# A change to a kernel

A Trainium2 kernel in raw Bass. Each change is traced through the code before it is run; then its result is given, and at the end why.

## The inputs

From the reference program:

~~~python
D_MODEL = 1024
BATCH = 1
SEQ = 256
DEPTH = 2
N_MIXERS = 2
N_REC_LAYERS = (DEPTH + 1) // 2
N_ATT_LAYERS = DEPTH // 2
EPS = 1e-6
D_RNN = D_MODEL
RG_BLOCKS = 4
RG_BW = D_RNN // RG_BLOCKS
CONV_W = 4
RG_C = 8.0
H_ATT = 16
D_QK = 64
D_V = 64
D_LAT = 128
H_IDX = 8
D_IDX = 64
TOPK_MAX = 256
Q_BLOCK = 128
ATT_SCALE = D_QK ** -0.5
IDX_W_SCALE = (H_IDX ** -0.5) * (D_IDX ** -0.5)
ATT_IN_SPLITS = [H_ATT * D_QK,
                 H_ATT * D_QK + D_LAT,
                 H_ATT * D_QK + D_LAT + H_IDX * D_IDX,
                 H_ATT * D_QK + D_LAT + H_IDX * D_IDX + D_IDX]
ATT_IN_DIM = ATT_IN_SPLITS[-1] + H_IDX
NUM_BUCKETS = 32
MAX_DISTANCE = 128
MAX_EXACT = NUM_BUCKETS // 2
D_FF = 4 * D_MODEL
DEPTH_2 = 1
GRID_W = 64
CTX_LEN = 256
D_BRANCH = D_MODEL // 2
NA_HEAD_DIM = 64
NA_HEADS = D_BRANCH // NA_HEAD_DIM
WIN_ROWS = 8
WIN_COLS = 16
Q_COLS = 16
BAND_COLS = min(Q_COLS + WIN_COLS, GRID_W)
SHORT_CONV_W = 3
CONF_CONV_W = 31
N_BRANCH = 3
NEG_INF = -1e30
def setup_inputs(seed=0):
    out = dict(first_inputs(seed))
    for name, value in second_inputs(seed + 1).items():
        if name != "x":
            out[name + "_2"] = value
    return out
def setup_inputs(seed=0):
    import zlib
    import numpy as np
    out = dict(_drawn_inputs(seed))
    spreads = {}
    factors = {'rec_b_a': 8.0,
     'rec_b_x': 8.0,
     'att_kv_norm_g': 7.488,
     'ctx_2': 2.742,
     'q_norm_g_2': 8.0,
     'k_norm_g_2': 8.0,
     'rpb_2': 52.912,
     'conv_conf_b_2': 8.0,
     'ln_conf_g_2': 5.851,
     'ln_conf_b_2': 25.811}
    for name, (base, spread) in spreads.items():
        noise = np.random.default_rng([zlib.crc32(name.encode()), seed]).standard_normal(out[name].shape)
        drawn = base * np.exp(spread * noise) if base else spread * noise
        out[name] = __import__('jax').numpy.asarray(drawn.astype(out[name].dtype))
    for name, factor in factors.items():
        out[name] = (out[name] * factor).astype(out[name].dtype)
    return out
~~~

## The kernel

This version passes the check below. Parts that the changes do not touch are left out, as marked.

~~~python
from contextlib import ExitStack
import numpy as np
import concourse.bass as bass
from concourse import mybir
F32 = mybir.dt.float32
F32R = mybir.dt.float32r
ACT = mybir.ActivationFunctionType
ALU = mybir.AluOpType
P = 128
S = 256
D = 1024
DT = D // P
# ... lines 13 to 27 left out
DB = 512
BT = DB // P
# ... lines 30 to 32 left out
CC_W = 31
# ... lines 34 to 38 left out
STAGES = [("xr", 2), ("gate", 4), ("up0", 16), ("down0", 16),
          ("lat", 3), ("q", 4), ("ukuv", 1), ("att_out", 4), ("up1", 16), ("down1", 16),
          ("ck", 2), ("cv", 2), ("k", 2), ("q2", 2), ("v", 2), ("ca", 2), ("cg", 2), ("za", 2), ("cz", 2),
          ("bb", 2), ("bc", 2), ("bv", 2), ("bz", 2), ("gates", 12), ("out_a", 2), ("out_b", 2), ("out_c", 2),
          ("w_o2", 4)]
U0 = {}
_u = 0
for _n, _c in STAGES:
    U0[_n] = _u
    _u += _c
UNITS = _u
NUNITS = dict(STAGES)
PLAIN = [("xr_first", 2), ("w_ax0", 1), ("w_ax1", 1), ("rec_out", 4)]
N0 = {}
_u = 0
for _n, _c in PLAIN:
    N0[_n] = 2 * _u
    _u += _c
# ... lines 57 to 70 stand in the diff
C0 = {}
_u = 0
for _n, _c in COLS:
    C0[_n] = _u
    _u += _c
NCOLS = _u
CC_TAPS = {"za": 7, "cz": 8, "bb": 6, "bc": 6, "bv": 6, "bz": 8}
ADA_ORDER = [16, 17, 18, 19, 20, 21, 0, 1, 2, 3, 4, 5, 22, 23, 6, 7, 8, 9, 10, 11, 12, 13, 14, 15]
ADA_M = 3 * DT
ADA_DOWN = [[14, 15], [16, 17], [18], [19], [20], [21], [22], [23]]
class Chain:
# ... lines 82 to 87 left out
    def wait(self, n=None):
        self.eng.wait_ge(self.sem, self.n if n is None else n)
    def link(self, ins):
        self(ins)
        self.wait()
# ... lines 93 to 106 left out
def build(nc, w, plain_w, ada_w, x_in, ctx_in, cond_in, cols_in, wi_in, relb_in, rpb_in, c_ident, c_caus, c_oh, c_grp, c_grpT, c_col,
          rel_scratch, out):
    with ExitStack() as ctx:
        def sb(name, shape, dt=F32, scope=ctx):
            return scope.enter_context(nc.sbuf_tensor(name, shape, dt))
        def sem(name):
            return ctx.enter_context(nc.semaphore(name))
# ... lines 114 to 117 left out
        xh = sb("xh", [P, 12, S], F32R)
        xl = sb("xl", [P, 12, S], F32R)
# ... lines 120 to 128 left out
        ada = sb("ada", [P, ADA_M, 2])
# ... lines 130 to 134 left out
        gfs = sb("gfs", [P, DT])
        gf2 = sb("gf2", [P, DT])
        h5_sq, h5_acc, h5_rt, h5_r = (ada_prod[:, i * S:(i + 1) * S] for i in range(4))
# ... lines 138 to 140 left out
        hch = sb("hch", [P, DT, S], F32R)
        hcl = sb("hcl", [P, DT, S], F32R)
        with ExitStack() as room5:
            with ExitStack() as room:
                q2 = sb("q2", [P, BT, S], F32, room)
                kk = sb("kk", [P, BT, 2 * S], F32, room)
                bl = sb("bl", [P, 2, 2, 2 * S], F32, room)
            gt = sb("gt", [P, 3 * DT, S], F32, room5)
# ... lines 149 to 160 left out
            za = sb("za", [P, BT, S], F32, room5)
            bb = sb("bb", [P, BT, S], F32, room5)
            bc = sb("bc", [P, BT, S], F32, room5)
            cvp = sb("cvp", [P, BT, S + 2], F32, room5)
            bz = sb("bz", [P, BT, S], F32, room5)
            ca = sb("ca", [P, BT, S], F32, room5)
            cg = sb("cg", [P, BT, S], F32, room5)
            up = sb("up", [P, BT, S + CC_W - 1], F32, room5)
            cu = sb("cu", [P, BT, S], F32, room5)
            cz = sb("cz", [P, BT, S], F32, room5)
# ... lines 171 to 220 left out
        bank = [ctx.enter_context(nc.psum_tensor(f"bank{i}", [P, 512], F32)) for i in range(8)]
# ... lines 222 to 238 left out
        S_ = {n: sem(n) for n in names}
# ... lines 240 to 244 left out
        def col(name, i=0, n=1):
            return cols[:, C0[name] + i:C0[name] + i + n]
        def wide(ap, n=2):
            return ap.unsqueeze(1).to_broadcast([P, n, S])
        def two(b):
            return b[:, :].rearrange("p (a n) -> p a n", a=2)
        def x5(t):
            return (bb if t < BT else bc)[:, t % BT]
# ... lines 253 to 256 left out
        KV_BANK = (2, 3, 0, 1)
# ... lines 258 to 300 left out
        def _(pool):
            ch = Chain(pool, S_["pool_chain"])
            G = nc.gpsimd
            G.memset(ones[:], 1.0).then_inc(S_["ones_ready"], 1)
            G.memset(eps[:], EPS).then_inc(S_["ones_ready"], 1)
            G.memset(eps2[:], EPS * EPS).then_inc(S_["ones_ready"], 1)
            G.memset(xr[:, :, 0:CONV_W - 1], 0.0).then_inc(S_["borders_ready"], 1)
# ... lines 308 to 326 left out
            def add_squares(src, t, dst, last):
                ch.link(G.tensor_tensor(t, src, src, ALU.mult))
                ins = G.tensor_tensor(dst, dst, t, ALU.add)
# ... lines 330 to 340 left out
            def squares_by_tile(k, f0, before=None, after=None):
                zero_acc(k)
                for m in range(DT):
                    if before:
                        before(m)
                    pool.wait_ge(S_["bank_emptied"], f0 + m + 1)
# ... lines 347 to 357 left out
            for h in range(2):
                for n in (2 * h, 2 * h + 1):
                    t2 = slice(2 * n, 2 * n + 2)
                    pool.wait_ge(S_["rg_bank_read"], 8 * h + 4 + 2 * (n % 2) + 2)
                    G.tensor_tensor(iu[:, t2], iu[:, t2], xc[:, t2], ALU.mult).then_inc(S_["ixc_ready"], 1)
                for n in (2 * h, 2 * h + 1):
                    t2 = slice(2 * n, 2 * n + 2)
                    pool.wait_ge(S_["decay_ready"], 2 * n + 2)
                    G.tensor_tensor(a2[:, t2], ra[:, t2], ra[:, t2], ALU.mult).then_inc(S_["a2_ready"], 1)
            squares_by_pair(x, 1, lambda j: pool.wait_ge(S_["bank_emptied"], F0["rec_out"] + j + 1),
                            after=lambda j: load_ada(2 + j))
            def mlp_squares(name):
                u0, f0 = U0["up" + name], F0["up" + name]
                def square(q, r):
                    pool.wait_ge(S_["bank_emptied"], q * 4 + (r + 1 - u0 + f0))
                    G.tensor_tensor(sqb[:, r % 2], tq[:, r % 2], tq[:, r % 2], ALU.mult).then_inc(S_["h_square"], 1)
# ... lines 374 to 376 left out
            pool.wait_ge(S_["chunk_used"], 2 * U0["up0"])
# ... lines 378 to 391 left out
            def add_ctx_squares(m):
                if m < 4:
                    pool.wait_ge(S_["ctx_squared"], 2 * m + 2)
                    if m:
                        ins = G.tensor_tensor(R[:, 0], R[:, 0], rctx[:], ALU.add).then_inc(S_["ctx_added"], 1)
                        pool.wait_ge(S_["ctx_added"], 2 * m)
                    ins = G.tensor_tensor(R[:, 0], R[:, 0], sqt[:, 1], ALU.add)
# ... lines 399 to 403 left out
            pool.wait_ge(S_["bank_emptied"], F0["lat"] + 1)
            G.tensor_tensor(csq[:], ci[:, 0], ci[:, 0], ALU.mult).then_inc(S_["c_square"], 1)
            squares_by_pair(x, 4, lambda j: pool.wait_ge(S_["bank_emptied"], F0["att_out"] + j + 1))
            mlp_squares("1")
            def scale_ctx(m):
                if m == 0:
                    pool.wait_ge(S_["rstd_ready"], 3)
                G.tensor_tensor(cx[:, m], cx[:, m], rctx[:], ALU.mult).then_inc(S_["ctx_scaled"], 1)
            squares_by_tile(5, F0["down1"], scale_ctx)
            pool.wait_ge(S_["ctx_modulated"], DT)
            pool.wait_ge(S_["ctx_lo"], DT)
            for dst, src in ((colm[:], c_col), (grp[:], c_grp), (grpT[:], c_grpT)):
                pool.dma_start(dst, src).then_inc(S_["consts5_loaded"], 16)
# ... lines 417 to 425 left out
            def mask_bias(h):
                pool.wait_ge(s_bl[h % 2], 64 * (h // 2 + 1))
                G.tensor_tensor(bl[:, h % 2, :, 0:S], bl[:, h % 2, :, 0:S], wide(colm[:]), ALU.add)\
                    .then_inc(S_["bias2_ready"], 1)
            G.memset(bl[:, :, :, S:2 * S], 0.0).then_inc(S_["borders5_ready"], 1)
            load_bias(0)
            load_bias(1)
            G.memset(cvp[:, :, 0:1], 0.0).then_inc(S_["borders5_ready"], 1)
# ... lines 434 to 441 stand in the diff
            mask_bias(1)
            for h in range(2, H2):
                load_bias(h)
# ... lines 445 to 456 stand in the diff
            def acc3(dst, slot, off, rh, rlo, start, stop):
                hi, lo = whi[:, slot, off:off + P], wlo[:, slot, off:off + P]
                mmul(dst, hi, rh, start=start, stop=False)
                mmul(dst, hi, rlo, start=False, stop=False)
                return mmul(dst, lo, rh, start=False, stop=stop)
            def chunk_ready(q, r, c):
                pe.wait_ge(S_["w_lo_ready"], q * 8 + 2 * r + c + 1)
            def emptied(n, s="bank_emptied"):
                if not (isinstance(n, int) and n < 2):
                    pe.wait_ge(S_[s], n - 1)
            def gemm(u0, n, f0, rhs, parity=None, banks=(0, 1), s="bank_emptied", first_wait=None, free=None):
                def unit(q, r):
                    par = (r - u0 + f0) % 2
                    b = bank[banks[par]]
                    if free is not None:
                        free(q * 4 + r - u0)
                    else:
                        emptied(q * 4 + (r - u0 + f0), s)
                    for c in range(2):
                        chunk_ready(q, r, c)
                        for k in range(DT):
                            if first_wait is not None and c == 0 and isinstance(q, int) and q * 4 + r == u0:
                                first_wait(k)
                            mm = acc3(b[:, c * S:(c + 1) * S], (2 * r + c) % 4, k * P, *rhs(k), k == 0, k == DT - 1)
                        mm.then_inc(S_["chunk_used"], 1)
                quads(pe, u0, u0 + n, unit)
# ... lines 483 to 488 stand in the diff
                return hch[:, k], hcl[:, k]
            def ctx_square_sum():
                pe.wait_ge(S_["ctx_added"], 7)
                pe.wait_ge(S_["root_ready"], 2)
                mmul(TURN[:, 0:S], ones[:], R[:, 0], start=True, stop=True).then_inc(S_["sum_in_psum"], 1)
            def square_sum(k):
# ... lines 495 to 499 left out
            def plain_gemm(name, unit, f, rhs, first_wait=None):
                b = bank[f % 2]
                if f >= 2:
                    pe.wait_ge(S_["bank_emptied"], f - 1)
                for c in range(2):
                    n = N0[name] + 2 * unit + c
                    pe.wait_ge(s_plain[n % NR], 16 * (n // NR + 1))
                    for k in range(DT):
                        if first_wait is not None and c == 0:
                            first_wait(k)
# ... lines 510 to 533 left out
            mmul(bank[4][0:H1, 0:RLEN], relb[:], reloh[:], start=True, stop=True).then_inc(S_["rel_psum"], 1)
            gemm(U0["xr"], 1, F0["xr"] + 2, xs, first_wait=lambda k: pe.wait_ge(S_["x_lo_ready"], k + 1))
# ... lines 536 to 544 left out
            def mlp(name, i, ks):
                base = (8, 24)[i]
                stage("up" + name, xs, n=1, first_wait=lambda k: pe.wait_ge(S_["x_lo_ready"], base + k + 1))
                square_sum(ks)
                stage("up" + name, xs, skip=1)
                u0, f0 = U0["down" + name], F0["down" + name]
                def unit(q, r):
# ... lines 552 to 554 left out
                    if half == 0:
                        pe.wait_ge(S_["bank_emptied"], q * 2 + ((r - u0) // 2 + f0 - 1))
                    for c in range(2):
# ... lines 558 to 563 left out
                        mm.then_inc(S_["chunk_used"], 1)
# ... lines 565 to 571 left out
            stage("lat", xs, n=1, first_wait=lambda k: pe.wait_ge(S_["x_lo_ready"], 16 + k + 1))
# ... lines 573 to 591 left out
            pe.wait_ge(S_["bank_emptied"], F0["lat"] + 3)
# ... lines 593 to 607 left out
            for n in range(DT):
                if n == 4:
                    pe.wait_ge(S_["bank_emptied"], F0["q"] + 4)
# ... lines 611 to 614 left out
            mm.then_inc(S_["chunk_used"], 1)
            chunk_ready(0, 0, 2 * u + 1)
            sl = (2 * u + 1) % 4
            for b in range(QB):
                for hf in range(2):
                    pe.wait_ge(S_["kv_emptied"], 2 * b + hf + 1)
                    dst = bank[KV_BANK[2 * b + hf]][:, :]
# ... lines 622 to 628 left out
            mm.then_inc(S_["chunk_used"], 1)
# ... lines 630 to 651 left out
            def outs(g):
# ... lines 653 to 656 left out
                for i in range(nt):
                    for kb in range(nk // P):
                        for e in range(2):
                            j, f0 = (2 * i + e) * (nk // P) + kb, (t0 + i) * P + 64 * e
                            mm = mmul(OUTS[g % 2][64 * e:64 * e + 64, i * P:(i + 1) * P], V[:, kb, f0:f0 + 64],
# ... lines 662 to 668 left out
                    pe.wait_ge(S_["kv_emptied"], 8)
                if g < NG:
                    logits(g)
                if 2 <= g < NG + 2:
                    turn(pt, 3, "probs_ready", "turned_copied", "probs_turned", g - 2)
                if g >= 3:
                    outs(g - 3)
# ... lines 676 to 690 stand in the diff
                    for i in range(2):
                        k = 4 * unit + 2 * c + i
                        wh, wl = whi[:, sl, i * 512:(i + 1) * 512], wlo[:, sl, i * 512:(i + 1) * 512]
                        for b in range(QB):
                            tok = slice(b * P, (b + 1) * P)
                            dst = bank[(f0 + b) % 2][:, :]
                            mmul(dst, rh[:, k, tok], wh, start=k == 0, stop=False)
# ... lines 698 to 715 stand in the diff
                    rows = slice(32 * t, 32 * t + 32)
                    mm = mmul(bank[2 + t][:, (1 - s) * S:(2 - s) * S], grpT[rows, s], rqi[rows], start=True, stop=True)
            mm.then_inc(S_["qk_spread"], 1)
            stage("ca", xs, n=1)
            pe.wait_ge(S_["qk_normed"], 4)
            for t in range(BT):
                rows = slice(32 * t, 32 * t + 32)
                mm = mmul(bank[2 + t][:, 0:S], grpT[rows, 2], rqi[rows], start=True, stop=True)
# ... lines 724 to 752 left out
            def with_attention(name, first=0):
                for i in range(first, NUNITS[name]):
                    if name in G0:
                        gemm(U0[name] + i, 1, G0[name] + i, xs, banks=(2, 3), s="act_bank_emptied")
                    else:
                        stage(name, xs, skip=i, n=1)
                    attend(U0[name] + i)
# ... lines 760 to 766 stand in the diff
            pe.wait_ge(S_["conf_conv"], BT)
# ... lines 768 to 780 stand in the diff
                    emptied(F0[name] + j)
                    C = 2 * U0[name] + j
                    chunk_ready(0, 0, C)
                    for m in range(2):
                        for k in range(BT):
                            mm = acc3(bank[(F0[name] + j) % 2][:, m * S:(m + 1) * S], C % 4, (m * BT + k) * P,
                                      xh[:, YS[i] + k], xl[:, YS[i] + k], k == 0, k == BT - 1)
                    mm.then_inc(S_["chunk_used"], 1)
            def free_out(j):
                if j < 2:
                    pe.wait_ge(S_["bank_emptied"], F0["w_o2"] + j - 1)
                else:
                    pe.wait_ge(S_["out_ready"], 2 * (j - 1))
            for j in range(4):
                gemm(U0["w_o2"] + j, 1, F0["w_o2"] + j, hcs, free=lambda _, j=j: free_out(j),
                     first_wait=(lambda k: pe.wait_ge(S_["merged_lo"], k // 2 + 1)) if j == 0 else None)
        @block.scalar
        def _(act):
            A = nc.scalar.activation
            ch = Chain(act, S_["act_chain"])
            def split_chunk(q, c):
                sl = c % 4
                if not (isinstance(q, int) and 8 * q + c < 4):
                    act.wait_ge(S_["chunk_used"], q * 8 + (c - 3))
                act.wait_ge(s_raw[sl], q * 32 + 16 * (c // 4 + 1))
                A(whi[:, sl], raw[:, sl], ACT.Copy).then_inc(S_["w_hi_ready"], 1)
# ... lines 807 to 816 left out
            def x_hi(t, g):
                A(xh[:, t], x[:, t], ACT.Copy, scale=col(g, t)).then_inc(S_["x_hi_ready"], 1)
            def root(k):
# ... lines 820 to 822 left out
                A(rt[:], TURN[:, 0:S], ACT.Sqrt, bias=eps[:], scale=1.0 / D).then_inc(S_["root_ready"], 1)
# ... lines 824 to 827 left out
            for t in range(DT):
                act.wait_ge(s_x[t // 2], 16)
                A(gate[:, t], x[:, t], ACT.Copy, scale=col("g_mix0", t)).then_inc(S_["xg_ready"], 1)
# ... lines 831 to 835 left out
            A(lamt[:, 2], lamt[:, 1], ACT.Ln, bias=ones[:, 0:1]).then_inc(S_["lam_parts"], 1)
            A(lamt[:, 3], col("lam", 0, 8), ACT.Relu, scale=-1.0).then_inc(S_["lam_parts"], 1)
            root(0)
            split(0, 1)
            def gelu(j):
                act.wait_ge(S_["bank_emptied"], F0["gate"] + j + 1)
                A(gate[:, 2 * j:2 * j + 2], gate[:, 2 * j:2 * j + 2], ACT.Gelu_apprx_tanh).then_inc(S_["gate_ready"], 1)
            def sigmoids(h):
                for i, (dst, b) in enumerate(((ra, "b_a"), (iu, "b_x"))):
                    act.wait_ge(S_["plain_used"], N0[f"w_ax{h}"] + i + 1)
                    for e in range(4):
                        t = 4 * h + e
                        A(dst[:, t], bank[2 + 2 * i + e // 2][:, (e % 2) * S:(e % 2 + 1) * S], ACT.Sigmoid,
                          bias=col(b, t)).then_inc(S_["rg_bank_read"], 1)
# ... lines 850 to 854 left out
            def decays(h):
                ch.wait()
                for t in range(4 * h, 4 * h + 4):
                    A(ra[:, t], ra[:, t], ACT.Exp, scale=lamt[:, 5, t:t + 1]).then_inc(S_["decay_ready"], 1)
# ... lines 859 to 862 left out
            A(cond[:], cond[:], ACT.Silu).then_inc(S_["cond_ready"], 1)
# ... lines 864 to 881 left out
            for j in range(4):
                act.wait_ge(S_["bank_emptied"], F0["rec_out"] + j + 1)
# ... lines 884 to 892 left out
            def mlp(name, k, g_next, base):
                u0, f0 = U0["up" + name], F0["up" + name]
                def unit(q, r):
# ... lines 896 to 900 left out
                    act.wait_ge(S_["bank_emptied"], q * 4 + (r + 1 - u0 + f0))
# ... lines 902 to 904 left out
                for m in range(DT):
# ... lines 906 to 912 left out
                    act.wait_ge(S_["bank_emptied"], F0["down" + name] + m + 1)
                    if g_next:
                        x_hi(m, g_next)
                    if name == "1":
                        act.wait_ge(S_["ctx_modulated"], m + 1)
                        A(hch[:, m], cx[:, m], ACT.Copy).then_inc(S_["ctx_hi"], 1)
            mlp("0", 1, "g_mix1", 0)
            act.wait_ge(S_["wi_loaded"], 16)
            A(wihl[:, :, 0:H_IDX], wiw[:], ACT.Copy).then_inc(S_["wi_hi"], 1)
# ... lines 922 to 924 left out
            A(identr[:], ident[:], ACT.Copy).then_inc(S_["identr_ready"], 1)
# ... lines 926 to 928 left out
            A(crt[:], TURN[:, 0:S], ACT.Sqrt, bias=eps[:], scale=1.0 / LAT).then_inc(S_["c_root"], 1)
            for g in range(8):
# ... lines 931 to 937 left out
                if g == 1:
                    act.wait_ge(S_["c_normed"], 1)
                    A(cnh[:], cn[:], ACT.Copy).then_inc(S_["c_hi"], 1)
            ahead(U0["ukuv"])
            for j in range(4):
                if j < 3:
                    act.wait_ge(S_["k_full"], j + 1)
                else:
                    act.wait_ge(S_["chunk_used"], 2 * U0["ukuv"] + 1)
                c = KV_BANK[j]
                A(kT[:, 2 * c:2 * c + 2], two(bank[c]), ACT.Copy).then_inc(S_["kv_emptied"], 1)
            for j in range(4):
                if j < 3:
                    act.wait_ge(S_["v_full"], j + 1)
                else:
                    act.wait_ge(S_["chunk_used"], 2 * U0["ukuv"] + 2)
                A(V[:, j // 2, (j % 2) * 512:(j % 2 + 1) * 512], bank[KV_BANK[j]][:, :], ACT.Copy).then_inc(S_["kv_emptied"], 1)
# ... lines 955 to 966 left out
            def copy_turned(g):
# ... lines 968 to 970 left out
                A(pT[:, g % 2], TURN[:, :], ACT.Copy).then_inc(S_["turned_copied"], 1)
            for g in range(NG + 3):
# ... lines 973 to 976 left out
                if g >= 3:
# ... lines 978 to 980 left out
                    A(hch[:, t0:t0 + nt, b * P:(b + 1) * P], o.rearrange("p (a n) -> p a n", n=P), ACT.Copy).then_inc(S_["outs_hi"], 1)
            for j in range(4):
                ahead(U0["att_out"] + j)
                act.wait_ge(S_["bank_emptied"], F0["att_out"] + j + 1)
                x_hi(2 * j, "g_mlp1")
                x_hi(2 * j + 1, "g_mlp1")
            mlp("1", 4, None, 0)
            ahead(U0["ck"])
            act.wait_ge(S_["h5_sum"], 1)
            A(h5_rt, OUTB[:, 0:S], ACT.Sqrt, bias=eps2[:], scale=1.0 / D).then_inc(S_["h5_root"], 1)
# ... lines 991 to 1000 stand in the diff
            ahead(U0["cv"] + 1)
            for t in range(5, DT):
                h5_hi(t)
            for name in ("k", "q2"):
                for i in range(2):
                    ahead(U0[name] + i)
            ahead(U0["v"])
            act.wait_ge(S_["qk_sums"], 1)
            A(rq, OUTB[:, 0:S], ACT.Sqrt, bias=eps[:], scale=1.0 / 64).then_inc(S_["qk_root"], 1)
            ahead(U0["v"] + 1)
            ahead(U0["ca"])
# ... lines 1012 to 1019 left out
            def copy_turned2(g):
# ... lines 1021 to 1023 left out
                A(pT2[:, g % 2], TURN[:, :], ACT.Copy).then_inc(S_["turned2_copied"], 1)
            def copy_out2(p):
                t, b = p // 2, p % 2
                act.wait_ge(S_["outs2_full"], p + 1)
                A(oT[:, t, b * P:(b + 1) * P], OUTB[:, 0:P], ACT.Copy).then_inc(S_["outs2_copied"], 1)
# ... lines 1029 to 1037 left out
            def empty(name, i, dst, fn):
                act.wait_ge(S_["chunk_used"], 2 * (U0[name] + i) + 2)
                A(dst[:, 2 * i:2 * i + 2], two(bank[2 + (G0[name] + i) % 2]), fn).then_inc(S_["act_bank_emptied"], 1)
# ... lines 1041 to 1043 left out
            for name in ("cg", "za", "cz", "bb", "bc", "bv", "bz"):
                for i in range(2):
                    ahead(U0[name] + i)
                    if name in dsts:
                        empty(name, i, *dsts[name])
                    attend(U0[name] + i)
            for i in range(5):
                ahead(U0["gates"] + i)
                if i:
                    empty("gates", i, gt, ACT.Sigmoid)
                attend(U0["gates"] + i)
                if i == 0:
                    act.wait_ge(S_["logits2_full"], NG2)
                    empty("gates", i, gt, ACT.Sigmoid)
            def ys_hi(i):
                act.wait_ge(S_[("ya_ready", "yb_ready", "yc_ready")[i]], 1)
                A(xh[:, YS[i]:YS[i] + 4], (oT, bb, cu)[i][:], ACT.Copy).then_inc(S_["ys_hi"], 1)
            for i in range(5, 12):
# ... lines 1062 to 1072 stand in the diff
            ys_hi(1)
            for name in ("out_a", "out_b", "out_c"):
                for j in range(2):
# ... lines 1076 to 1086 stand in the diff
            for j in range(3):
                ahead(U0["w_o2"] + j)
        @block.vector
        def _(dve):
            V_ = nc.vector
            ch = Chain(dve, S_["dve_chain"])
            def split_chunk(q, c):
                sl = c % 4
                dve.wait_ge(S_["w_hi_ready"], q * 8 + (c + 1))
                V_.tensor_tensor(wlo[:, sl], raw[:, sl], whi[:, sl].bitcast(F32), ALU.subtract)\
# ... lines 1097 to 1111 left out
            def rstd(k, dst):
                dve.wait_ge(S_["root_ready"], k + 1)
                V_.reciprocal(dst, rt[:]).then_inc(S_["rstd_ready"], 1)
                dve.wait_ge(S_["rstd_ready"], k + 1)
            def full(u, c=1):
                dve.wait_ge(S_["chunk_used"], 2 * u + c + 1)
            def emptied(ins):
                ins.then_inc(S_["bank_emptied"], 1)
# ... lines 1120 to 1132 left out
            ch.link(V_.tensor_tensor(lamt[:, 1], lamt[:, 2], lamt[:, 3], ALU.add))
            V_.tensor_scalar(lamt[:, 4], lamt[:, 1], RG_C, None, ALU.mult).then_inc(S_["lam_ready"], 1)
            V_.tensor_scalar(lamt[:, 5], lamt[:, 1], -RG_C, None, ALU.mult).then_inc(S_["lam_ready"], 1)
            def conv(j):
                for k in range(CONV_W):
                    for t in (2 * j, 2 * j + 1):
                        wk = col("conv_w", k * DT + t)
                        if k == 0:
                            ins = V_.tensor_scalar(xc[:, t], xr[:, t, 0:S], wk, col("conv_b", t), ALU.mult, ALU.add)
                        else:
                            ins = V_.scalar_tensor_tensor(xc[:, t], xr[:, t, k:k + S], wk, xc[:, t], ALU.mult, ALU.add)
                        if k == CONV_W - 1:
                            ins.then_inc(S_["conv_ready"], 1)
                        else:
                            ch(ins)
                            if t % 2:
# ... lines 1149 to 1155 stand in the diff
            def one_minus_a2(n):
                t2 = slice(2 * n, 2 * n + 2)
                dve.wait_ge(S_["a2_ready"], n + 1)
                V_.scalar_tensor_tensor(tv[:, t2], a2[:, t2], 1.0, tv[:, t2], ALU.add, ALU.mult)\
                    .then_inc(S_["one_minus_a2"], 1)
            def scan(n):
                t2 = slice(2 * n, 2 * n + 2)
                dve.wait_ge(S_["rg_scale"], n + 1)
                dve.wait_ge(S_["ixc_ready"], n + 1)
                ch.link(V_.tensor_tensor(iu[:, t2], iu[:, t2], a2[:, t2], ALU.mult))
                for t in (2 * n, 2 * n + 1):
                    ch(V_.tensor_tensor_scan(tv[:, t], ra[:, t], iu[:, t], 0.0, ALU.mult, ALU.add))
# ... lines 1168 to 1172 left out
            def empty_xr(j):
# ... lines 1174 to 1180 left out
                dve.wait_ge(S_["bank_emptied"], j + 1)
# ... lines 1182 to 1187 left out
            V_.tensor_copy(relt[:], bank[4][0:H1, 0:RLEN]).then_inc(S_["rel_table"], 1)
# ... lines 1189 to 1249 left out
            def mlp(name, i, k, g_next, base):
                u0, f0 = U0["up" + name], F0["up" + name]
# ... lines 1252 to 1257 left out
                def unit(q, r):
# ... lines 1259 to 1263 left out
                    dve.wait_ge(S_["chunk_used"], q * 8 + (2 * r + 2))
# ... lines 1265 to 1272 left out
                for m in range(DT):
# ... lines 1274 to 1295 left out
                    if name == "1":
                        dve.wait_ge(S_["bank_emptied"], F0["down1"] + m + 1)
# ... lines 1298 to 1329 left out
            def scores(g):
                b, n = (0, P) if g < 4 else (1, S)
                dst = score[:, 0:P] if b == 0 else score[:, P:P + S]
                dve.wait_ge(S_["dots_relu"], g + 1)
                for i in range(2):
                    h = 2 * (2 * (g % 4 // 2) + i) + g % 2
                    prev = (caus[:, 0:P] if b == 0 else caus[:, P:P + S]) if h == 0 else dst
                    ins = V_.scalar_tensor_tensor(dst, rl[:, g % 2, i * n:(i + 1) * n], wi[:, b, h:h + 1], prev,
# ... lines 1338 to 1343 left out
            def topk(b, i0, i1):
                dst = score[:, 0:P] if b == 0 else score[:, P:P + S]
# ... lines 1346 to 1350 left out
                if i1 == TOPK // 8:
                    ch.link(V_.tensor_scalar(am, dst, 0.5 * TAKEN, MASKED, ALU.is_gt, ALU.mult))
                    V_.tensor_tensor(am, am.bitcast(F32), cs, ALU.add).then_inc(S_["mask_ready"], 1)
            dve.wait_ge(S_["caus_loaded"], 16)
            for j in range(4):
# ... lines 1356 to 1360 left out
                if j == 1:
                    dve.wait_ge(S_["c_hi"], 1)
                    V_.tensor_tensor(cnl[:], cn[:], cnh[:].bitcast(F32), ALU.subtract).then_inc(S_["c_lo"], 1)
# ... lines 1364 to 1391 left out
            def outs_lo(g):
# ... lines 1393 to 1396 left out
                ins = V_.tensor_tensor(hcl[:, t, tok], o.rearrange("p (a n) -> p a n", n=P),
# ... lines 1398 to 1408 left out
            for j in range(4):
                ahead(U0["att_out"] + j)
                add_to_x("att_out", j, x[:, 2 * j:2 * j + 2])
                x_lo(2 * j, "g_mlp1", 24 + 2 * j + 1)
                x_lo(2 * j + 1, "g_mlp1", 24 + 2 * j + 2)
            def ctx_lo(m):
                dve.wait_ge(S_["ctx_hi"], m + 1)
                V_.tensor_tensor(hcl[:, m], cx[:, m], hch[:, m].bitcast(F32), ALU.subtract).then_inc(S_["ctx_lo"], 1)
            def norm_squares(m):
                dst = h5_sq if m else h5_acc
                ins = V_.scalar_tensor_tensor(dst, x[:, m], gf2[:, m:m + 1], x[:, m], ALU.mult, ALU.mult)
                if m:
                    ch.link(ins)
                    dve.wait_ge(S_["h5_squares"], m)
                    ins = V_.tensor_tensor(h5_acc, h5_acc, h5_sq, ALU.add)
                ins.then_inc(S_["h5_squares"], 1)
            ch.link(V_.tensor_tensor(gfs[:], gs[:, :, 0], col("g_final", 0, DT), ALU.mult))
            ch.link(V_.tensor_tensor(gf2[:], col("g_final", 0, DT), col("g_final", 0, DT), ALU.mult))
# ... lines 1427 to 1449 stand in the diff
            h5_lo(DT - 1)
            ahead(U0["cv"] + 1)
            def copy_values(name, a):
                full(U0[name] + 1)
                for b in range(QB):
                    emptied(V_.tensor_copy(vv[:, a + b], bank[(F0[name] + b) % 2][:, :]))
# ... lines 1456 to 1465 stand in the diff
            ahead(U0["v"] + 1)
            copy_values("v", 0)
            ahead(U0["ca"])
            dve.wait_ge(S_["qk_spread"], 1)
            for t in range(BT):
                V_.scalar_tensor_tensor(kk[:, t], kk[:, t], col("k_g"), bank[2 + t][:, :], ALU.mult, ALU.mult)\
                    .then_inc(S_["qk_normed"], 1)
            copy_out("ca", 0, ca[:, 0:2])
            dve.wait_ge(S_["qk_spread"], 2)
            for t in range(BT):
                V_.scalar_tensor_tensor(q2[:, t], q2[:, t], qg8[:], bank[2 + t][:, 0:S], ALU.mult, ALU.mult)\
# ... lines 1477 to 1498 left out
            taps = [(k, t) for k in range(CC_W) for t in range(BT)]
            marks = {}
            def conf_taps(n):
                for _ in range(min(n, len(taps))):
                    k, t = taps.pop(0)
                    wk = col("conf_w", k * BT + t)
                    if t in marks:
                        ch.wait(marks[t])
                    if k == 0:
                        ins = V_.tensor_scalar(cu[:, t], up[:, t, 0:S], wk, col("conf_b", t), ALU.mult, ALU.add)
                    else:
                        ins = V_.scalar_tensor_tensor(cu[:, t], up[:, t, k:k + S], wk, cu[:, t], ALU.mult, ALU.add)
                    if k == CC_W - 1:
                        ins.then_inc(S_["conf_conv"], 1)
                    else:
                        marks[t] = ch(ins)
# ... lines 1515 to 1517 left out
            for name in ("cg", "za", "cz", "bb", "bc", "bv", "bz"):
                for i in range(2):
# ... lines 1520 to 1526 left out
                    if name == "bv":
                        full(u)
                        if i == 0:
                            dve.wait_ge(S_["borders5_ready"], 5)
                            dve.wait_ge(S_["bank_emptied"], F0["bc"] + 2)
                        emptied(V_.tensor_tensor(cvp[:, t2, 1:S + 1], bc[:, t2], two(bank[(F0[name] + i) % 2]), ALU.mult))
                    attend(u)
                    if name == "za" and i == 0:
                        dve.wait_ge(S_["act_bank_emptied"], G0["cg"] + 2)
                        dve.wait_ge(S_["bank_emptied"], F0["ca"] + 2)
# ... lines 1537 to 1541 left out
            def short_conv():
                dve.wait_ge(S_["bank_emptied"], F0["bv"] + 2)
                for k in range(SC_W):
                    for t in range(BT):
                        wk = col("short_w", k * BT + t)
                        if k == 0:
                            ch(V_.tensor_scalar(bc[:, t], cvp[:, t, 0:S], wk, None, ALU.mult))
                            continue
                        ins = V_.scalar_tensor_tensor(bc[:, t], cvp[:, t, k:k + S], wk, bc[:, t], ALU.mult, ALU.add)
                        if k == SC_W - 1:
                            ins.then_inc(S_["short_conv"], 1)
                        else:
                            ch(ins)
                    if k < SC_W - 1:
                        ch.wait()
            def ys_lo(i):
                dve.wait_ge(S_[("ya_ready", "yb_ready", "yc_ready")[i]], 1)
                dve.wait_ge(S_["ys_hi"], i + 1)
                t = slice(YS[i], YS[i] + 4)
                V_.tensor_tensor(xl[:, t], (oT, bb, cu)[i][:], xh[:, t].bitcast(F32), ALU.subtract).then_inc(S_["ys_lo"], 1)
            for i in range(12):
# ... lines 1563 to 1589 stand in the diff
                V_.tensor_tensor(hcl[:, 2 * j:2 * j + 2], merged[:, 2 * j:2 * j + 2],
                                 hch[:, 2 * j:2 * j + 2].bitcast(F32), ALU.subtract).then_inc(S_["merged_lo"], 1)
            for i, name in enumerate(("out_a", "out_b", "out_c")):
# ... lines 1593 to 1601 stand in the diff
                    b = two(bank[(F0[name] + j) % 2])
                    g = gt[:, 8 * i + 2 * j:8 * i + 2 * j + 2]
                    dst = merged[:, 2 * j:2 * j + 2]
                    if i == 0:
                        emptied(V_.tensor_tensor(dst, g, b, ALU.mult))
                        continue
                    emptied(V_.tensor_tensor(g, g, b, ALU.mult))
                    dve.wait_ge(S_["bank_emptied"], F0[name] + j + 1)
                    ins = V_.tensor_tensor(dst, dst, g, ALU.add)
# ... lines 1611 to 1668 left out
    g["att_out"] = tiles(i["att_w_o"][0])
# ... lines 1670 to 1676 left out
    g["q2"], g["ca"], g["cg"], g["za"], g["cz"] = (tiles(part(n)) for n in (0, 8, 9, 3, 10))
    g["bb"], g["bc"], g["bv"], g["bz"] = (tiles(part(n)) for n in (4, 5, 6, 7))
    g["gates"] = tiles(z[:, 11 * DB:])
# ... lines 1680 to 1700 left out
def kernel(**inputs):
# ... lines 1702 to 1706 left out
    ada = i["w_ada_2"][0].T.reshape(ADA_M, P, D)[ADA_ORDER]
# ... lines 1708 to 1723 left out
~~~

## The check

Each version is built for the chip and then run in the instruction-level simulator with its race detector on. The run must end, and the outputs must be finite and agree with the reference within bounds. A version can fail by a data race, a semaphore race, a deadlock, NaN or inf, wrong values, a read of memory that it has not written, or a refusal by the build. The simulator fills memory that was never written with NaN and refuses most reads of bytes that still belong to an earlier tile.

## Change 1, to the kernel above

~~~diff
--- before.py
+++ after.py
@@ -57,14 +57,14 @@
 NPLAIN = 2 * _u
 NR = 4
 FILLS = [("xr", 4), ("gate", 4), ("rec_out", 4), ("up0", 16), ("down0", 8), ("lat", 3), ("q", 4),
-         ("att_out", 4), ("up1", 16), ("down1", 8), ("ck", 2), ("cv", 2), ("k", 2), ("q2", 2), ("v", 2), ("ca", 2),
+         ("att_out", 4), ("up1", 16), ("down1", 8), ("cv", 2), ("k", 2), ("q2", 2), ("v", 2), ("ca", 2),
          ("bb", 2), ("bc", 2), ("bv", 2), ("out_a", 4), ("out_b", 4), ("out_c", 4), ("w_o2", 4)]
 F0 = {}
 _u = 0
 for _n, _c in FILLS:
     F0[_n] = _u
     _u += _c
-G0 = {"cg": 0, "za": 2, "cz": 4, "bz": 6, "gates": 8}
+G0 = {"ck": 0, "cg": 2, "za": 4, "cz": 6, "bz": 8, "gates": 10}
 COLS = [("g_mix0", 8), ("g_mlp0", 8), ("g_mix1", 8), ("g_mlp1", 8), ("g_final", 8), ("conv_w", 32), ("conv_b", 8),
         ("b_a", 8), ("b_x", 8), ("lam", 8), ("kv_g", 1), ("g2", 8), ("b_ada", 24), ("q_g", 1), ("k_g", 1),
         ("short_w", 12), ("conf_w", 124), ("conf_b", 4), ("ln_g", 4), ("ln_b", 4)]
@@ -434,8 +434,12 @@
             G.memset(cvp[:, :, S + 1:S + 2], 0.0).then_inc(S_["borders5_ready"], 1)
             G.memset(up[:, :, 0:CC_W // 2], 0.0).then_inc(S_["borders5_ready"], 1)
             G.memset(up[:, :, S + CC_W // 2:], 0.0).then_inc(S_["borders5_ready"], 1)
+            pool.wait_ge(S_["h5_lo"], DT)
             for i, (src, name) in enumerate(((kk[:, :, S:2 * S], "ck"), (kk[:, :, 0:S], "k"), (q2[:], "q2"))):
-                pool.wait_ge(S_["bank_emptied"], F0[name] + 2)
+                if name == "ck":
+                    pool.wait_ge(S_["act_bank_emptied"], G0[name] + 2)
+                else:
+                    pool.wait_ge(S_["bank_emptied"], F0[name] + 2)
                 G.tensor_tensor(qsq[i][:], src, src, ALU.mult).then_inc(S_["qk_squared"], 1)
             pool.wait_ge(S_["consts5_loaded"], 48)
             mask_bias(0)
@@ -445,12 +449,12 @@
                 mask_bias(h)
             pool.wait_ge(S_["act_bank_emptied"], G0["bz"] + 2)
             ch.link(G.tensor_tensor(bb[:], bb[:], bz[:], ALU.mult))
-            pool.wait_ge(S_["short_conv"], BT)
-            G.tensor_tensor(bb[:], bb[:], bc[:], ALU.mult).then_inc(S_["yb_ready"], 1)
             pool.wait_ge(S_["outs2_copied"], NG2 // 2)
             G.tensor_tensor(oT[:], oT[:], za[:], ALU.mult).then_inc(S_["ya_ready"], 1)
             pool.wait_ge(S_["conf_centred"], 1)
             G.tensor_tensor(ca[:], cu[:], cu[:], ALU.mult).then_inc(S_["conf_squared"], 1)
+            pool.wait_ge(S_["short_conv"], BT)
+            G.tensor_tensor(bb[:], bb[:], bc[:], ALU.mult).then_inc(S_["yb_ready"], 1)
         @block.tensor
         def _(pe):
             mmul = nc.tensor.matmul
@@ -483,6 +487,8 @@
             def stage(name, rhs, skip=0, n=None, **kw):
                 n = NUNITS[name] - skip if n is None else n
                 gemm(U0[name] + skip, n, F0[name] + skip, rhs, **kw)
+            def ctx_keys(i, **kw):
+                gemm(U0["ck"] + i, 1, G0["ck"] + i, hcs, banks=(4, 5), s="act_bank_emptied", **kw)
             def xs(k):
                 return xh[:, k], xl[:, k]
             def hcs(k):
@@ -676,15 +682,15 @@
             pe.wait_ge(S_["outs_lo"], NG)
             stage("att_out", hcs)
             mlp("1", 1, 4)
-            stage("ck", hcs, n=1, first_wait=lambda k: pe.wait_ge(S_["ctx_lo"], k + 1))
+            ctx_keys(0, first_wait=lambda k: pe.wait_ge(S_["ctx_lo"], k + 1))
             pe.wait_ge(S_["h5_squares"], DT)
             mmul(OUTB[:, 0:S], ones[:], h5_acc, start=True, stop=True).then_inc(S_["h5_sum"], 1)
             square_sum(5)
-            stage("ck", hcs, skip=1)
-            def values(name, rh, rlo, unit):
+            ctx_keys(1)
+            def values(name, rh, rlo, unit, after):
                 u, f0 = U0[name] + unit, F0[name]
                 if unit == 0:
-                    pe.wait_ge(S_["bank_emptied"], f0)
+                    pe.wait_ge(S_["bank_emptied"], F0[after] + NUNITS[after] // (1 if after == "cv" else 2))
                 for c in range(2):
                     chunk_ready(0, 0, 2 * u + c)
                     sl = (2 * u + c) % 4
@@ -698,18 +704,19 @@
                             mmul(dst, rh[:, k, tok], wl, start=False, stop=False)
                             mm = mmul(dst, rlo[:, k, tok], wh, start=False, stop=k == DT - 1)
                     mm.then_inc(S_["chunk_used"], 1)
-            values("cv", hch, hcl, 0)
-            values("cv", hch, hcl, 1)
-            stage("k", xs, first_wait=lambda k: pe.wait_ge(S_["h5_lo"], k + 1))
-            stage("q2", xs)
-            values("v", xh, xl, 0)
+            values("cv", hch, hcl, 0, "down1")
+            values("cv", hch, hcl, 1, "down1")
+            gemm(U0["k"], 2, F0["k"], xs, banks=(4, 5), first_wait=lambda k: pe.wait_ge(S_["h5_lo"], k + 1),
+                 free=lambda j: pe.wait_ge(S_["act_bank_emptied"], G0["ck"] + j + 1))
+            gemm(U0["q2"], 2, F0["q2"], xs, free=lambda j: None, banks=(2, 3))
+            values("v", xh, xl, 0, "cv")
             pe.wait_ge(S_["consts5_loaded"], 48)
             for s in range(3):
                 pe.wait_ge(S_["qk_squared"], s + 1)
                 for t in range(BT):
                     mm = mmul(OUTB[32 * t:32 * t + 32, 0:S], grp[:, s], qsq[s][:, t], start=s == 0, stop=s == 2)
             mm.then_inc(S_["qk_sums"], 1)
-            values("v", xh, xl, 1)
+            values("v", xh, xl, 1, "cv")
             pe.wait_ge(S_["qk_rstd"], 1)
             for s in (1, 0):
                 for t in range(BT):
@@ -760,7 +767,7 @@
             with_attention("ca", 1)
             for name in ("cg", "za", "cz", "bb", "bc", "bv", "bz"):
                 with_attention(name)
-            for i in range(8):
+            for i in range(7):
                 gemm(U0["gates"] + i, 1, G0["gates"] + i, xs, banks=(2, 3), s="act_bank_emptied")
                 if i < 5:
                     attend(U0["gates"] + i)
@@ -768,13 +775,13 @@
             for t in range(BT):
                 mm = mmul(TURN[:, 0:S], ones[:], cu[:, t], start=t == 0, stop=t == BT - 1)
             mm.then_inc(S_["conf_sum"], 1)
-            for i in range(8, 10):
+            for i in range(7, 9):
                 gemm(U0["gates"] + i, 1, G0["gates"] + i, xs, banks=(2, 3), s="act_bank_emptied")
             pe.wait_ge(S_["conf_squared"], 1)
             for t in range(BT):
                 mm = mmul(OUTB[:, 0:S], ones[:], ca[:, t], start=t == 0, stop=t == BT - 1)
             mm.then_inc(S_["conf_var"], 1)
-            gemm(U0["gates"] + 10, 2, G0["gates"] + 10, xs, banks=(2, 3), s="act_bank_emptied")
+            gemm(U0["gates"] + 9, 3, G0["gates"] + 9, xs, banks=(2, 3), s="act_bank_emptied")
             for i, name in enumerate(("out_a", "out_b", "out_c")):
                 pe.wait_ge(S_["ys_lo"], i + 1)
                 for j in range(4):
@@ -991,10 +998,15 @@
             root(5)
             def h5_hi(t):
                 act.wait_ge(S_["h5_ready"], t + 1)
-                A(xh[:, t], x5(t), ACT.Copy).then_inc(S_["h5_hi"], 1)
+                A(xh[:, t], x5(t), ACT.Identity, bias=ada[:, t, 0:1]).then_inc(S_["h5_hi"], 1)
+            def copy_ctx_keys(i):
+                act.wait_ge(S_["chunk_used"], 2 * (U0["ck"] + i) + 2)
+                A(kk[:, 2 * i:2 * i + 2, S:2 * S], two(bank[4 + i]), ACT.Copy).then_inc(S_["act_bank_emptied"], 1)
             ahead(U0["ck"] + 1)
-            for t in range(2):
-                h5_hi(t)
+            copy_ctx_keys(0)
+            h5_hi(0)
+            h5_hi(1)
+            copy_ctx_keys(1)
             ahead(U0["cv"])
             for t in range(2, 5):
                 h5_hi(t)
@@ -1062,11 +1074,16 @@
                 ahead(U0["gates"] + i)
                 if i == 5:
                     act.wait_ge(S_["logits2_read"], NG2)
-                empty("gates", i, gt, ACT.Sigmoid)
-                if i == 10:
+                if i == 9:
                     act.wait_ge(S_["conf_var"], 1)
                     act.wait_ge(S_["rstd_ready"], 6)
                     A(rt[:], OUTB[:, 0:S], ACT.Sqrt, bias=eps[:], scale=1.0 / DB).then_inc(S_["conf_root"], 1)
+                if i == 10:
+                    act.wait_ge(S_["conf_normed"], 1)
+                    for t in range(BT):
+                        A(cu[:, t], cu[:, t], ACT.Silu, scale=col("ln_g", t), bias=col("ln_b", t))\
+                            .then_inc(S_["conf_act"], 1)
+                empty("gates", i, gt, ACT.Sigmoid)
                 if i == 8:
                     ys_hi(0)
             act.wait_ge(S_["chunk_used"], 2 * U0["out_a"])
@@ -1076,11 +1093,6 @@
                     if name == "out_b" and j == 1:
                         ys_hi(2)
                     ahead(U0[name] + j)
-                    if name == "out_a" and j == 0:
-                        act.wait_ge(S_["conf_normed"], 1)
-                        for t in range(BT):
-                            A(cu[:, t], cu[:, t], ACT.Silu, scale=col("ln_g", t), bias=col("ln_b", t))\
-                                .then_inc(S_["conf_act"], 1)
             for j in range(4):
                 act.wait_ge(S_["merged_ready"], j + 1)
                 A(hch[:, 2 * j:2 * j + 2], merged[:, 2 * j:2 * j + 2], ACT.Copy).then_inc(S_["merged_hi"], 1)
@@ -1149,7 +1161,8 @@
                                 ch.wait()
             def h5_lo(t):
                 dve.wait_ge(S_["h5_hi"], t + 1)
-                V_.tensor_tensor(xl[:, t], x5(t), xh[:, t].bitcast(F32), ALU.subtract).then_inc(S_["h5_lo"], 1)
+                V_.scalar_tensor_tensor(xl[:, t], x5(t), ada[:, t, 0:1], xh[:, t].bitcast(F32), ALU.add, ALU.subtract)\
+                    .then_inc(S_["h5_lo"], 1)
             def empty_gate(j):
                 full(U0["gate"] + j)
                 emptied(V_.tensor_tensor(gate[:, 2 * j:2 * j + 2], two(bank[j % 2]), wide(R[:, 0]), ALU.mult))
@@ -1427,23 +1440,20 @@
             ch.link(V_.tensor_scalar(gf2[:], gf2[:], EPS, None, ALU.add))
             mlp("1", 1, 4, None, 0)
             ahead(U0["ck"])
-            def copy_out(name, j, dst):
+            def copy_out(name, j, dst, b0=0):
                 full(U0[name] + j)
-                emptied(V_.tensor_copy(dst, two(bank[(F0[name] + j) % 2])))
+                emptied(V_.tensor_copy(dst, two(bank[b0 + (F0[name] + j) % 2])))
             def h5(t):
                 if t == 0:
                     dve.wait_ge(S_["consts5_loaded"], 48)
-                ch.link(V_.scalar_tensor_tensor(x5(t), x[:, t], gfs[:, t:t + 1], h5_r, ALU.mult, ALU.mult))
-                V_.tensor_scalar(x5(t), x5(t), ada[:, t, 0:1], None, ALU.add).then_inc(S_["h5_ready"], 1)
+                V_.scalar_tensor_tensor(x5(t), x[:, t], gfs[:, t:t + 1], h5_r, ALU.mult, ALU.mult).then_inc(S_["h5_ready"], 1)
                 if t:
                     h5_lo(t - 1)
             dve.wait_ge(S_["h5_root"], 1)
             ch.link(V_.reciprocal(h5_r, h5_rt))
             ahead(U0["ck"] + 1)
-            copy_out("ck", 0, kk[:, 0:2, S:2 * S])
             for t in range(2):
                 h5(t)
-            copy_out("ck", 1, kk[:, 2:4, S:2 * S])
             ahead(U0["cv"])
             for t in range(2, DT):
                 h5(t)
@@ -1456,10 +1466,10 @@
             copy_values("cv", 2)
             for i in range(2):
                 ahead(U0["k"] + i)
-                copy_out("k", i, kk[:, 2 * i:2 * i + 2, 0:S])
+                copy_out("k", i, kk[:, 2 * i:2 * i + 2, 0:S], 4)
             for i in range(2):
                 ahead(U0["q2"] + i)
-                copy_out("q2", i, q2[:, 2 * i:2 * i + 2])
+                copy_out("q2", i, q2[:, 2 * i:2 * i + 2], 2)
             ahead(U0["v"])
             dve.wait_ge(S_["qk_root"], 1)
             V_.reciprocal(rqi, rq).then_inc(S_["qk_rstd"], 1)
@@ -1563,27 +1573,29 @@
                 u = U0["gates"] + i
                 ahead(u)
                 attend(u)
-                if i == 0:
-                    short_conv()
-                elif i <= 6:
-                    conf_taps(7 if i < 6 else len(taps))
-                if i == 8:
+                if i <= 5:
+                    conf_taps(7 if i < 5 else len(taps))
+                if i == 7:
                     dve.wait_ge(S_["conf_sum"], 1)
                     V_.scalar_tensor_tensor(cu[:], wide(TURN[:, 0:S], BT), -1.0 / DB, cu[:], ALU.mult, ALU.add)\
                         .then_inc(S_["conf_centred"], 1)
-                if i == 7:
+                if i == 6:
                     rstd(5, R[:, 0])
                     for t in range(DT):
                         ins = V_.scalar_tensor_tensor(x[:, t], x[:, t], col("g_final", t), R[:, 0], ALU.mult, ALU.mult)
                     ch(ins)
+                if i == 8:
+                    short_conv()
                 if i == 9:
                     ys_lo(0)
-                if i == 11:
+                if i == 10:
                     ch.wait()
                     dve.wait_ge(S_["conf_root"], 1)
                     ch.link(V_.reciprocal(R[:, 0], rt[:]))
                     V_.tensor_tensor(cu[:], cu[:], wide(R[:, 0], BT), ALU.mult).then_inc(S_["conf_normed"], 1)
-            ys_lo(1)
+                if i == 11:
+                    dve.wait_ge(S_["conf_act"], BT)
+                    V_.tensor_tensor(cu[:], cu[:], cz[:], ALU.mult).then_inc(S_["yc_ready"], 1)
             dve.wait_ge(S_["act_bank_emptied"], G0["gates"] + 12)
             def merged_lo(j):
                 dve.wait_ge(S_["merged_hi"], j + 1)
@@ -1593,9 +1605,8 @@
                 for j in range(4):
                     if j % 2 == 0:
                         ahead(U0[name] + j // 2)
-                    if i == 0 and j == 3:
-                        dve.wait_ge(S_["conf_act"], BT)
-                        V_.tensor_tensor(cu[:], cu[:], cz[:], ALU.mult).then_inc(S_["yc_ready"], 1)
+                    if i == 0 and j == 2:
+                        ys_lo(1)
                     if i == 1 and j == 2:
                         ys_lo(2)
                     dve.wait_ge(S_["chunk_used"], 2 * U0[name] + j + 1)
~~~

### Trace

1. The diff, in its order.
- FILLS drops "ck" and G0 gains "ck": 0. With DEPTH 2, F0 becomes down1 63, cv 71, k 73, q2 75, v 77, ca 79. G0 becomes ck 0, cg 2, za 4, cz 6, bz 8, gates 10.
- Pool: a wait on h5_lo; ck squares wait on act_bank_emptied; the yb product moves last.
- PE: ck goes to banks 4,5, k to 4,5 and q2 to 2,3. values() gets new waits. Gates split 7/2/3 around conf_sum and conf_var.
- ACT: h5_hi adds the ada bias; copy_ctx_keys writes kk; conf_root and Silu move into gates 9 and 10.
- DVE: h5 loses its add, h5_lo adds ada; copy_out takes b0; short_conv, rstd(5), centring, norm and the yc product move; ys_lo(1) goes to out_a j == 2.

2. Counters. bank_emptied loses two DVE increments (the ck copies) and F0 loses two from cv on, so later counts agree and parities stay. act_bank_emptied gains two from copy_ctx_keys, first on ACT, and later G0 rises by 2. The total is 2+2+2+2+2+12 = 22, equal to `G0["gates"] + 12`. A raw number in an unprinted line cannot be checked; the printed waits are all symbolic.

3. ck banks. `ctx_keys(0)`: f0 = 0, parity 0, bank 4. `ctx_keys(1)`: u0 moves with i and f0 = 1, bank 5. emptied(0) and emptied(1) do not wait (n < 2). copy_ctx_keys(i) reads `bank[4 + i]` after chunk_used 2*(82+i)+2, which is 166 and 168. Bank and count match. Earlier layer-1 users of banks 4,5 lie before `pe.wait_ge(S_["outs_lo"], NG)`. The TURN and OUTB definitions are unprinted; their use beside banks 0 to 5 elsewhere suggests the last two banks.

4. k banks, the suspicious place. U0["k"] = 86, f0 = 73. Unit 0: parity 1, bank 5; unit 1: bank 4. free(0) waits act_bank_emptied >= 1, which shows only that bank 4 was emptied, while unit 0 writes bank 5, whose emptying is count 2. Can PE start k unit 0 while ACT still reads bank 5? first_wait asks h5_lo >= 1, reached from h5_hi(0), which ACT issues before copy_ctx_keys(1). That does not cover it.

5. Another path for step 4: `chunk_ready` for k's first chunk, number 172. split_chunk on ACT waits `chunk_used` >= 172-3 = 169, which needs a cv chunk done, and it issues in a later `ahead`. copy_ctx_keys(1) needs only 168 and stands before `ahead(U0["cv"])`. Could chunk 172 be split inside an earlier ahead? The printed `ahead(U0["ck"] + 1)` would have to reach three units on, with only four chunk slots; ahead's body is left out, but its place beside each unit fits one unit ahead. So w_hi_ready for chunk 172 follows the bank 5 copy on ACT, w_lo_ready follows from DVE, and PE waits on it. The Trainium skill's TensorE page calls ACT a strict FIFO, and engine-attached increments fire on completion. The short count is covered by the weight chain.

6. The copy-out side. copy_out("k", i, ..., 4) reads bank 4+(73+i)%2: 5 then 4. q2 reads 2+(75+i)%2: 3 then 2; PE with banks (2,3) and f0 75 writes 3 then 2. q2 has no free wait; the last users of banks 2,3 were in layer-1 attention, ordered by outs_lo. qk_spread later writes banks 2 to 5 behind qk_rstd, which rests on qk_squared 3, hence on bank_emptied F0["q2"]+2. Both copies are complete by then.

7. values. cv waits 63 + 16//2 = 71, so down1 is emptied. v waits 71+2 = 73, so cv is emptied. v uses banks 1,0, and k and q2 no longer touch them. ca's first fill is 79, bank 1, waiting 78: v's first copy. The counts close.

8. kk from ACT: who held these bytes, which share the late-layer room? ACT has passed down1's bank_emptied for every m. ck's matmuls waited ctx_lo up to 8, and root(5) needs pool's squares through square_sum(5). bl is a separate tensor. Pool reads kk's context half after act_bank_emptied 2. DVE scales kk after qk_spread, which follows qk_squared.

9. h5. xh = x5 + ada through Identity with a [P,1] bias, and xl = (x5 + ada) - xh: the same sum as before. DVE's read of x5 is ordered by h5_ready, then ACT, then h5_hi. ada was read by DVE before, and ACT reads it after h5_ready. Operands are SBUF with per-partition scalars, a legal form.

10. Deadlock near ck. PE ck0 needs ctx_lo; then h5_sum, square_sum(5) and ck1 run without needing copy_ctx_keys. ACT h5_hi(0) and h5_hi(1) need DVE h5, which needs consts5_loaded from pool DMAs issued before pool's new h5_lo wait. h5_lo(7) needs nothing that pool does after that wait. No cycle.

11. Gates. Of the 124 taps, 7 go in each of i = 0..4 and all that are left at i = 5. PE waits conf_conv after gate 6, whose weights DVE splits no later than i = 5. rstd(5) runs at i = 6 and conf_root on ACT at 9 waits rstd_ready 6, so rt is safe. Centring at 7 waits conf_sum, after gate 6. Pool: outs2_copied is complete in the attention slots, then conf_centred, then short_conv from DVE i = 8. No earlier DVE step needs yb.

12. ACT 9 waits conf_var, which PE issues after gate 8, before gate 9. ACT 10 waits conf_normed: DVE at i = 10 needs conf_root (ACT 9) and ys_lo(0) at 9 needs ACT 8's ys_hi(0). PE gate 11 needs gate 9 emptied, done before Silu. DVE 11 waits conf_act, issued in ACT 10. `ch.wait()` at i = 10 comes after short_conv's chain entries and covers the x scaling's read of R. The chain moves forward.

13. Out stages. ys_hi(1) waits `chunk_used` >= 2*U0["out_a"] and yb_ready. DVE ys_lo(1) at out_a j = 2 waits ys_hi 2, issued before ACT's out loop. PE finishes out_a without it and then needs ys_lo 2. yc_ready is raised at DVE 11, before ACT's ys_hi(2).

14. Weighing. The riskiest access is k's first write to bank 5 under a wait one too low. It is closed by `chunk_ready`, with the split queued on ACT behind copy_ctx_keys(1), the residual doubt being ahead's unprinted body. No other printed place fails. The forecast is that the version should pass.

Verdict before the run: it passes the check (chance of passing: 80 in 100).

### Result

The version passed the check. It also gave the right result on a Trainium2 chip.

## Why change 1 passed

A near version failed with a data race:

~~~text
PsumBankConflict: PSUM bank conflict (core 0): DVE READ(bank4) and the earlier PE WRITE(bank4) both use PSUM bank 4, partitions 0-31, and nothing orders them: the earlier instruction is PE instruction #4452 and engine DVE is only synchronized with PE instructions through #4446.
Prior Instruction I-4458 :  PE Matmult out=[dt.float32@bank4_set:[[512, 128], [1, 256]]] in=[dt.float32r@xh_set+256:[[3072, 128], [1, 256]], dt.float32r@wlo_set+2176:[[4096, 128], [1, 128]]] start_tensor_calc=False stop_tensor_calc=False tile_size=(128, 128) tile_position=(0, 0) 
[cut]
~~~

From that version to this one:

~~~diff
--- before.py
+++ after.py
@@ -1441,7 +1441,7 @@
             mlp("1", 1, 4, None, 0)
             ahead(U0["ck"])
-            def copy_out(name, j, dst, b0=None):
+            def copy_out(name, j, dst, b0=0):
                 full(U0[name] + j)
-                emptied(V_.tensor_copy(dst, two(bank[(F0[name] + j) % 2 if b0 is None else b0 + j])))
+                emptied(V_.tensor_copy(dst, two(bank[b0 + (F0[name] + j) % 2])))
             def h5(t):
                 if t == 0:
~~~

The easiest break is the bank of the `k` copies. PE writes `k` with `banks=(4, 5)` and parity `(r - u0 + f0) % 2`. `F0["k"]` is 73, so unit 0 goes to bank 5 and unit 1 to bank 4. `bank[b0 + (F0[name] + j) % 2]` with b0 = 4 reads 5, then 4. `q2` (75, b0 = 2) likewise matches 3, then 2.

The near version read `b0 + j`, bank 4 for `k` unit 0, after `full` had waited only for unit 0. The message's PE write takes `wlo_set+2176`: slot 2, offset 128. Chunk 174, unit 1's first, has slot 2, so this is its k = 1 term. Six matmuls (two k terms of three) separate #4446 from #4452, so #4446 is unit 0's last. The pair is the `k` copy and unit 1. The rule, from the code: the copy must read the bank that the awaited unit filled. The PSUM page makes a same-bank, same-quadrant overlap a hardware error; the near version on a chip is not run.

A second risk is `free(0)`, which waits for count 1 although bank 5 is emptied at count 2. The likely cover is chunk 172: its split on ACT stands behind `copy_ctx_keys(1)`, provided `ahead`, left out, runs about one unit ahead.

The trace in hindsight. The forecast was right, and step 6 decided it: it recounted the copies as 5, 4 and 3, 2, exactly what the near version got wrong. Step 4's short count is real: unit 0 writes bank 5 behind count 1. Step 5's figures hold: chunk 172, `chunk_used` 169, the bank 5 copy at 168.

Step 5 rests on the unprinted body of `ahead`, and steps 3 and 6 on unprinted layer-1 uses of banks 2 to 5. The simulator pass leaves no race found on those banks as run; the chip run, separately, gave the right result.

To carry over. When a matmul stage and its copy-out move to another bank pair, compute the fill number's parity on both sides: with an odd base the first unit lands in the second bank. Check also that each free wait counts the emptying of that same bank.
